# A change to a kernel

A Trainium2 kernel in raw Bass. Each change is traced through the code before it is run; then its result is given, and at the end why.

## The inputs

From the reference program:

~~~python
D_MODEL = 1024
BATCH = 1
SEQ = 256
DEPTH = 2
SC_WIDTH = D_MODEL // 2
SC_KERNEL = 3
MLA_HEADS = 8
MLA_NOPE = 64
MLA_ROPE = 32
MLA_V = 64
MLA_Q_RANK = 384
MLA_KV_RANK = 256
ROPE_BASE = 10000.0
Q_BLOCK = 128
IN_COLS = 3 * SC_WIDTH + MLA_Q_RANK + MLA_KV_RANK + MLA_ROPE
MIX_WIDTH = SC_WIDTH + MLA_HEADS * MLA_V
CONF_KERNEL = 31
CONF_WIDTH = D_MODEL
D_FF = 4 * D_MODEL
N_EVEN = (DEPTH + 1) // 2
N_ODD = DEPTH // 2
EPS = 1e-6
DEPTH_2 = 1
HEAD_DIM = 64
ROPE_THETA = 10000.0
NORM_EPS = 1e-6
NEG_INF = -1e30
DIFF_HEADS = 4
DIFF_V_DIM = 2 * HEAD_DIM
DIFF_WIDTH = DIFF_HEADS * DIFF_V_DIM
NSA_HEADS = 8
NSA_KV_GROUPS = 2
NSA_HEADS_PER_GROUP = NSA_HEADS // NSA_KV_GROUPS
NSA_WIDTH = NSA_HEADS * HEAD_DIM
KV_COLS = NSA_KV_GROUPS * HEAD_DIM
CMP_BLOCK = 32
CMP_STRIDE = 16
CMP_HIDDEN = 4 * HEAD_DIM
SLC_BLOCK = 64
SLC_TOPK = 16
WINDOW = 512
NSA_Q_BLOCK = 64
N_BRANCHES = 3
MIX_WIDTH_2 = DIFF_WIDTH + NSA_WIDTH
_drawn_inputs = setup_inputs
def setup_inputs(seed=0):
    out = dict(first_inputs(seed))
    for name, value in second_inputs(seed + 1).items():
        if name != "x":
            out[name + "_2"] = value
    return out
def setup_inputs(seed=0):
    import zlib
    import numpy as np
    out = dict(_drawn_inputs(seed))
    spreads = {}
    factors = {'even_q_norm': 8.0,
     'even_kv_norm': 7.534,
     'odd_b_pw1': 3.904,
     'odd_ln_b': 4.138,
     'lambda_q1_2': 200.0,
     'lambda_q2_2': 8.0,
     'lambda_k2_2': 8.0,
     'diff_subln_2': 3.244,
     'k_cmp_pos_2': 64.0,
     'v_cmp_pos_2': 4.585,
     'ffn_post_norm_2': 3.014,
     'lambda_k1_2': 8.0,
     'k_cmp_w1_2': 5.223,
     'k_cmp_w2_2': 5.025}
    for name, (base, spread) in spreads.items():
        noise = np.random.default_rng([zlib.crc32(name.encode()), seed]).standard_normal(out[name].shape)
        drawn = base * np.exp(spread * noise) if base else spread * noise
        out[name] = jnp.asarray(drawn.astype(out[name].dtype))
    for name, factor in factors.items():
        out[name] = (out[name] * factor).astype(out[name].dtype)
    return out
~~~

## The kernel

This version passes the check below. Parts that the changes do not touch are left out, as marked.

~~~python
from contextlib import ExitStack
import numpy as np
import concourse.bass as bass
from concourse import mybir
F32 = mybir.dt.float32
F32R = mybir.dt.float32r
BF16 = mybir.dt.bfloat16
I32 = mybir.dt.int32
ALU = mybir.AluOpType
ACT = mybir.ActivationFunctionType
AX = mybir.AxisListType.X
ds = bass.ds
P = 128
T = 256
M = T // P
D = 1024
KD = D // P
# ... lines 18 to 32 left out
HD = 64
DH = 4
LAM_INIT = 0.8 - 0.6 * float(np.exp(-0.3 * 0))
FF = 2816
FF_BLOCKS = FF // 256
PIECE = 2048
RING = 4
FF_RING = 3
C_ID, C_CAUSAL = 0, 128
# ... lines 42 to 45 left out
C_END = 632
# ... lines 47 to 52 left out
def shape_constants():
# ... lines 54 to 84 left out
    both = np.arange(FFT) < FFT - 2
    for i, (first, end) in enumerate(SPANS):
        at = tokens[i] - (first - CONV_PAD)
        inside = (at >= 0) & (at < FFT)
        c[:, C_FWD + i * P:C_FWD + (i + 1) * P] = np.where(inside[:, None], wave(is_sin, at), 0.0)
        at = tokens[i] - first
# ... lines 91 to 105 left out
FIRST = {}
_n = 0
for _name, _count in STAGES:
    FIRST[_name] = _n
# ... lines 110 to 115 left out
        self.eng, self.sem, self.count, self.turn, self.per = eng, sem, 0, None, 0
    def link(self, ins):
        self.count += 1
        ins.then_inc(self.sem, 1)
        self.eng.wait_ge(self.sem, self.count if self.turn is None else self.turn * self.per + self.count)
    def enter(self, turn, per):
        self.turn, self.per, self.at = turn, per, self.count
# ... lines 123 to 125 left out
        self.turn = None
def two_blocks(nc, a, out):
    with ExitStack() as ctx:
# ... lines 129 to 131 left out
        def S(name):
            if name not in sems:
                sems[name] = ctx.enter_context(nc.semaphore(name))
            return sems[name]
        raw = [sb(f"raw{i}", [P, PIECE]) for i in range(RING)]
        w_hi = [sb(f"w_hi{i}", [P, PIECE], F32R) for i in range(RING)]
        w_lo = [sb(f"w_lo{i}", [P, PIECE], F32R) for i in range(RING)]
        x = sb("x_res", [P, M, D])
        act_hl = sb("act_hl", [P, KD, 2 * T], F32R)
# ... lines 141 to 143 left out
        cst = sb("cst", [P, C_END])
# ... lines 145 to 148 left out
        ident = cst[:, C_ID:C_ID + P]
# ... lines 150 to 228 left out
        SCALE_LATER = (1, 3)
        junk = AR(0, M, D)
        gain_rows = AR(2048, P, p=KD)
        post_1, pre_1 = AR(4608, D), AR(7176, D)
        both_gains = (gain[0][:, :], AR(8200, D))
        gain_col = st[:, 176:176 + KD]
# ... lines 235 to 249 left out
        Z_GROUPS = ((0, 1), (1, 1), (2, 2), (4, 2), (6, 2))
# ... lines 251 to 262 left out
        ps = ctx.enter_context(nc.psum_tensor("ps", [P, 8, 512], F32))
        ACC, UP = 0, 4
# ... lines 265 to 268 left out
        def tall_out(bank, m, width=1024):
            return ps[:, bank + 2 * m:bank + 2 * m + 2, :].rearrange("p b n -> p (b n)")[:, 0:width]
        def turned(bank, k0, n):
            v = ps[:, bank:bank + 4, :].rearrange("p b (h t) -> p (b h) t", h=2)
            return v[:, k0:k0 + n, :]
        TILE_STEP = (4, 4)
        TILE_LOWS = sum(KD // n for n in TILE_STEP)
        def z_bank(k):
            return ps[:, UP + k % 4, T * (k // 4):T * (k // 4) + T]
        def turned_tile(bank, m, j):
            return ps[:, bank + 2 * m + j, :].rearrange("p (k t) -> p k t", k=4)
        def turned_part(bank, m, k0, n):
            return turned_tile(bank, m, k0 // 4)[:, k0 % 4:k0 % 4 + n, :]
        def score_bank(u):
            return UP if u < DH else ACC + 2 - 2 * (u % 2)
        def kcv_of(par, part):
            return kcv[64 * par:64 * par + 64, :, part, 0:256]
        def turned_windows(par):
            return ps[64 * par:64 * par + 64, ACC + 2:ACC + 4, :].rearrange("p a (i q) -> p a i q", q=2)[:, :, :, par]
        pos_cols = col[:, 0, VC["kpos"]:VC["kpos"] + 32].rearrange("p (a j) -> p a j", a=2)
# ... lines 289 to 300 left out
        piece = {}
# ... lines 302 to 319 left out
        for c, (n0, n) in enumerate(W2C):
            for j in range(4):
                k0, kn, c0, cn = (4 * (j % 2), 4, n0 + 512 * (j // 2), 512) if c == 2 else (2 * j, 2, n0, n)
# ... lines 323 to 328 left out
        def back(n):
            return RING if n < FIRST["ffn"] + FF_RING else FF_RING
# ... lines 331 to 341 left out
        def pv(tile, n):
            k, w = piece[n][0:2]
            return tile[slot_of(n)][:, 0:k * w].rearrange("p (k n) -> p k n", k=k)
        with nc.Block() as block:
            @block.sync
            def _(sp):
                def load(n):
                    k, w, srcs = piece[n]
                    if n >= back(n):
                        sp.wait_ge(S("w_split"), n - back(n) + 1)
                    dst = pv(raw, n)
                    for i, src in enumerate(srcs):
                        part = w // len(srcs)
                        sp.dma_start(dst[:, :, i * part:(i + 1) * part], src).then_inc(S(f"landed{slot_of(n)}"), 16)
                def load_gain(s, src):
                    if s >= 4:
                        sp.wait_ge(S("gain_used"), max(s, 6) - 3)
                    sp.dma_start(gain[s % 4][:, :], src.partition_broadcast(P)).then_inc(S(f"gain{s % 4}"), 16)
# ... lines 360 to 371 stand in the diff
                    sp.dma_start(dst, src).then_inc(S(sem), 16)
                small(cst[:, P:C_END], a["shape_constants"][:, P:C_END])
                for name, src in (("ln_g", a["odd_ln_g"][0]), ("ln_b", a["odd_ln_b"][0])):
                    n = src.shape[0] // P
                    small(rows[VC[name]:VC[name] + n, 0, :], src.rearrange("(k p) -> k p", p=P), "rows_in")
                small(rows[VC["sc"]:VC["sc"] + 12, 0, :], a["even_sc_kernel"][0].rearrange("t (c p) -> (t c) p", p=P),
                      "rows_in")
                for name, src in (("kpos", a["k_cmp_pos_2"][0]), ("vpos", a["v_cmp_pos_2"][0])):
                    small(rows[VC[name]:VC[name] + 16, 0, :], src.rearrange("(j q) d -> j (q d)", q=2), "rows_in")
                sp.dma_start(posi[:, :], a["positions"][0].rearrange("(m p) -> p m", p=P),
                              allow_slow_non_contiguous=True).then_inc(S("small"), 16)
                sp.dma_start(subln, a["diff_subln_2"][0].rearrange("(p o) -> p o", o=1),
                              allow_slow_non_contiguous=True).then_inc(S("small"), 16)
# ... lines 385 to 399 left out
                def load_in_loop(n, i, per, src, cols=None):
                    slot = n % RING if per == 4 else (n - FIRST["ffn"]) % FF_RING
                    sp.wait_ge(S("w_split"), i * per + (n - (RING if per == 4 else FF_RING) + 1))
# ... lines 403 to 405 left out
                    sp.dma_start(dst, src).then_inc(S(f"landed{slot}"), 16)
                def load_conv():
# ... lines 408 to 414 left out
                    sp.wait_ge(S("bias_zero"), 1)
# ... lines 416 to 448 left out
                f0 = FIRST["ffn"]
# ... lines 450 to 457 left out
                sp.wait_ge(S("pe_piece"), f0)
                load_gain(11, gains[11])
                n = N_PIECES - 1
                sp.wait_ge(S("w_split"), n - FF_RING + 1)
                sp.dma_start(raw[slot_of(n)][:, :].rearrange("p (k n) -> p k n", k=2),
                             w_down[:, 2 * FF_BLOCKS - 2:2 * FF_BLOCKS, :]).then_inc(S(f"landed{slot_of(n)}"), 16)
                for m in range(M):
                    for h in range(2):
                        sp.wait_ge(S("x_new"), 4 * 5 + 2 * m + h + 1)
                        sp.dma_start(out[0, m * P:(m + 1) * P, 512 * h:512 * h + 512], x[:, m, 512 * h:512 * h + 512])\
                            .then_inc(S("stored"), 16)
                sp.wait_ge(S("stored"), 16 * 2 * M)
            @block.gpsimd
            def _(gp):
                me = Steps(gp, S("pool_step"))
                cursor = [0]
                def hi(n):
                    gp.wait_ge(S(f"landed{slot_of(n)}"), landed_at(n))
                    if n >= back(n):
                        gp.wait_ge(S("pe_piece"), n - back(n) + 1)
                    w = width_of(n)
                    gp.tensor_scalar(w_hi[slot_of(n)][:, 0:w], raw[slot_of(n)][:, 0:w], 1.0, 0.0,
                                     ALU.mult, ALU.add).then_inc(S("w_hi"), 1)
                def hi_until(n):
                    while cursor[0] <= min(n, N_PIECES - 1):
                        hi(cursor[0])
                        cursor[0] += 1
                def hi_in_loop(n, turn, per):
                    each = landed_at(n + per) - landed_at(n)
                    gp.wait_ge(S(f"landed{slot_of(n)}"), turn * each + landed_at(n))
                    gp.wait_ge(S("pe_piece"), turn * per + (n - back(n) + 1))
# ... lines 489 to 503 stand in the diff
                    gp.wait_ge(S("ssq"), squares[0])
                    h = sums[:, 2 * m:2 * m + 1]
                    me.link(gp.tensor_scalar(h, h, sums[:, 2 * m + 1:2 * m + 2], eps, ALU.add, ALU.add))
                    gp.tensor_tensor(dst[:, m:m + 1], h, mhalf[:, 0:1], ALU.pow).then_inc(S("rstd"), 1)
                def next_eps(m):
# ... lines 509 to 511 left out
                    me.link(gp.tensor_scalar(h, h, ssx[:, 2 * m + 1:2 * m + 2], EPS, ALU.add, ALU.add))
# ... lines 513 to 520 left out
                def boundary(s, last):
# ... lines 522 to 524 left out
                    if s in SCALE_LATER:
# ... lines 526 to 529 left out
                        gp.wait_ge(S("w_hi"), cursor[0])
# ... lines 531 to 534 left out
                    if s == 4:
                        cursor[0] = last + 3
                        gp.wait_ge(S("w_hi"), cursor[0])
# ... lines 538 to 540 left out
                    else:
                        hi_until(last + 2)
                        row_rsqrt(rs_post, ssh, 1, eps[1])
                        row_rsqrt(rs_pre, ssx, 1)
                        cursor[0] = min(last + 4, FIRST["ffn"] + 2) + 1
                        gp.wait_ge(S("w_hi"), cursor[0])
                def first_rsqrt(m):
                    gp.wait_ge(S("first_sq"), 2 * m + 2)
# ... lines 549 to 562 stand in the diff
                me.link(gp.tensor_tensor(ss4, ss4, eps4, ALU.add))
                gp.tensor_tensor(rs4, ss4, mhalf[:, 0:4], ALU.pow).then_inc(S("lat_rstd"), 1)
                gp.wait_ge(S("first_rows"), 1)
                for i, (gate, row) in enumerate(((gate_b, first_row), (gate_c, first_row_2))):
                    gp.wait_ge(S("wide_read"), 2 * i + 2)
# ... lines 568 to 571 left out
                def mlp(n0, s):
# ... lines 573 to 576 left out
                    gp.wait_ge(S("w_hi"), cursor[0])
# ... lines 578 to 583 left out
                gp.wait_ge(S("w_hi"), cursor[0])
                boundary(1, FIRST["mlp0"] - 1)
                mlp(FIRST["mlp0"], 0)
                gp.wait_ge(S("w_hi"), cursor[0])
# ... lines 588 to 620 left out
                me.link(gp.tensor_scalar(ss8, ss8, 1.0 / P, EPS, ALU.mult, ALU.add))
                me.link(gp.tensor_tensor(rs8, ss8, mhalf, ALU.pow))
                for i in range(8):
                    ins = gp.tensor_scalar(od[:, i, :], od[:, i, :], rs8[:, i:i + 1], None, ALU.mult)
                ins.then_inc(S("o_normed"), 1)
                cursor[0] = FIRST["w_out_2"] + 4
# ... lines 627 to 633 stand in the diff
                        each = 32 if (q - f0 - 2) % 3 < 2 else 16
                        gp.wait_ge(S(f"landed{slot_of(q)}"), i * each + base)
                        gp.wait_ge(S("pe_piece"), i * 3 + (q - FF_RING + 1))
                        gp.sem_inc(S("pool_turn"), 1)
                        gp.tensor_scalar(w_hi[slot_of(q)][:, :], raw[slot_of(q)][:, :], 1.0, 0.0,
                                         ALU.mult, ALU.add).then_inc(S("w_hi"), 1)
                cursor[0] = f0 + 3 * (FF_BLOCKS - 1)
                hi_until(N_PIECES)
# ... lines 642 to 644 left out
            def _(dve):
                me = Steps(dve, S("dve_step"))
                link = me.link
                tt, stt, tsc = dve.tensor_tensor, dve.scalar_tensor_tensor, dve.tensor_scalar
                cursor = [0]
                def lo(n, turn=0, per=0):
                    w = width_of(n)
                    dve.wait_ge(S("w_hi"), turn * per + n + 1)
                    tt(w_lo[slot_of(n)][:, 0:w], raw[slot_of(n)][:, 0:w],
                       w_hi[slot_of(n)][:, 0:w].bitcast(F32), ALU.subtract).then_inc(S("w_split"), 1)
# ... lines 655 to 658 left out
                def lo_half(n, half):
# ... lines 660 to 662 left out
                    dve.wait_ge(S("w_hi"), n + 1)
# ... lines 664 to 670 left out
                def piece_done(n, turn=0, per=0):
                    dve.wait_ge(S("pe_piece"), turn * per + n + 1)
                def act_lo(src, k0, n, count, scale=1.0):
                    dve.wait_ge(S("act_hi"), count)
                    dst, high = act_hl[:, k0:k0 + n, T:2 * T], act_hl[:, k0:k0 + n, 0:T].bitcast(F32)
                    if scale == 1.0:
                        tt(dst, src, high, ALU.subtract).then_inc(S("act_lo"), 1)
                    else:
                        stt(dst, src, scale, high, ALU.mult, ALU.subtract).then_inc(S("act_lo"), 1)
                norms, rsts, outs, ssqs = [0], [0], [0], [0]
                his = [0]
# ... lines 682 to 699 left out
                def pre_tile_1(g):
                    dve.wait_ge(S(f"gain{g % 4}"), 16 * (g // 4 + 1))
                    stt(pre_1, x[:, 1, :], rs_pre[:, 1:2], gain[g % 4][:, :], ALU.mult, ALU.mult).then_inc(S("pre_1"), 1)
# ... lines 703 to 709 left out
                def add_pre_half(s, h):
                    dve.wait_ge(S("gained_1"), 2 * SCALE_LATER.index(s) + h + 1)
# ... lines 712 to 740 left out
                def low_half(m, bank, k0):
                    n = TILE_STEP[m]
                    his[0] += 1
                    dve.wait_ge(S("act_hi"), his[0])
                    k = slice(k0, k0 + n)
                    tt(act_hl[:, k, T + m * P:T + (m + 1) * P], turned_part(bank, m, k0, n),
                       act_hl[:, k, m * P:(m + 1) * P].bitcast(F32), ALU.subtract).then_inc(S("act_lo"), 1)
# ... lines 748 to 750 left out
                def boundary_later(s, last):
                    g, at, base = norms[0], SCALE_LATER.index(s), ssqs[0]
# ... lines 753 to 757 left out
                    dve.wait_ge(S("ssq"), base + 3)
# ... lines 759 to 761 left out
                    dve.wait_ge(S("ssq"), base + 4)
# ... lines 763 to 797 left out
                def rope(dst, src, cos, sin, ta, tb, half):
                    idx = (slice(None),) * (len(dst.shape) - 1)
                    first, second = idx + (slice(0, half),), idx + (slice(half, 2 * half),)
# ... lines 801 to 803 left out
                    return tt(dst, ta, tb, ALU.add)
                def first_lo_half(n, j):
                    dve.wait_ge(S("w_hi" if j else "front_hi"), n + 1)
                    c = slice(1024 * j, 1024 * j + 1024)
                    ins = tt(w_lo[n][:, c], raw[n][:, c], w_hi[n][:, c].bitcast(F32), ALU.subtract)
                    if j:
# ... lines 810 to 822 stand in the diff
                for m in range(M):
                    first_low(m, 0)
                first_lo_half(0, 0)
                first_lo_half(0, 1)
                for m in range(M):
                    first_low(m, 4)
                first_lo_half(1, 0)
                first_lo_half(1, 1)
                norms[0] = 1
                dve.sem_inc(S("gain_used"), 1)
                lo_until(2)
                dve.wait_ge(S("cols"), 1)
                dve.tensor_copy(col[:, 0, 0:VROWS], ps[:, ACC + 3, 0:VROWS]).then_inc(S("cols_read"), 1)
# ... lines 836 to 844 left out
                dve.wait_ge(S("small"), 16 * 12)
# ... lines 846 to 849 left out
                for i, quarter in enumerate((0.25, 0.0)):
                    turns = rt[:, 2 + i:3 + i, 0:32].rearrange("p o (m f) -> p (o m) f", m=2)
# ... lines 852 to 891 left out
                for i, (k, n) in enumerate(((0, 2), (2, 2), (4, 1))):
                    dve.wait_ge(S("lat_hi"), i + 1)
                    tt(hl2[:, k:k + n, T:2 * T], turned(ACC, k, n), hl2[:, k:k + n, 0:T].bitcast(F32),
                       ALU.subtract).then_inc(S("lat_lo"), 1)
# ... lines 896 to 1061 left out
                def silu(g):
                    k0, kn = Z_GROUPS[g]
# ... lines 1064 to 1066 left out
                def z_low(g):
                    k0, kn = Z_GROUPS[g]
# ... lines 1069 to 1179 left out
                def compressed_shift():
# ... lines 1181 to 1189 left out
                    tt(pcv, pcv, cmx.unsqueeze(2).to_broadcast([P, 16, 15]), ALU.subtract).then_inc(S("cshift"), 1)
# ... lines 1191 to 1233 left out
                for j in range(2):
                    his[0] += 1
                    dve.wait_ge(S("act_hi"), his[0])
                    stt(act_hl[:, 2 * j:2 * j + 2, T:2 * T], turned(ACC + 2, 2 * j, 2), subln,
                        act_hl[:, 2 * j:2 * j + 2, 0:T].bitcast(F32), ALU.mult, ALU.subtract).then_inc(S("act_lo"), 1)
# ... lines 1239 to 1244 left out
                f0 = FIRST["ffn"]
# ... lines 1246 to 1280 left out
            @block.scalar
            def _(act):
                me = Steps(act, S("act_step"))
                link = me.link
# ... lines 1285 to 1291 stand in the diff
                his = [0]
                def piece_done(n, turn=0, per=0):
                    act.wait_ge(S("pe_piece"), turn * per + n + 1)
                def act_high(src, k0, n, scale=1.0):
                    f(act_hl[:, k0:k0 + n, 0:T], src, ACT.Copy, scale=scale).then_inc(S("act_hi"), 1)
# ... lines 1297 to 1303 stand in the diff
                squares = [0]
                def square(m, src, total, at=0):
                    squares[0] += 1
                    f(junk[:, m, at:at + src.shape[1]], src, ACT.Square, scale=1.0 / D ** 0.5, accum_out=total)\
# ... lines 1308 to 1321 left out
                def high_tile(m, bank):
                    n = TILE_STEP[m]
                    for k0 in range(0, KD, n):
                        turns[0] += 1
                        act.wait_ge(S("turned"), turns[0])
                        f(act_hl[:, k0:k0 + n, m * P:(m + 1) * P], turned_part(bank, m, k0, n), ACT.Copy)\
                            .then_inc(S("act_hi"), 1)
# ... lines 1329 to 1361 left out
                def high_of_turned(bank, pairs):
                    for j in range(pairs):
                        turns[0] += 1
                        act.wait_ge(S("turned"), turns[0])
                        act_high(turned(bank, 2 * j, 2), 2 * j, 2)
                def first_square(m):
                    act.wait_ge(S(f"x_in{m}"), 16)
                    for h in range(2):
                        c = slice(512 * h, 512 * h + 512)
                        f(junk[:, m, c], x[:, m, c], ACT.Square, scale=1.0 / D ** 0.5,
                          accum_out=ssx[:, 2 * m + h:2 * m + h + 1]).then_inc(S("first_sq"), 1)
                def first_high(m, k0):
                    act.wait_ge(S("turned"), 2 * m + k0 // 4 + 1)
# ... lines 1375 to 1386 stand in the diff
                    piece_done(W_IN_WIDE[b] + 1)
                    for j in range(2):
                        if b:
                            act.wait_ge(S("wide_read"), 2 * b - 1 + j)
                        f(ctmp[:, 2 * j:2 * j + 2, :], ps[:, UP + 2 * j:UP + 2 * j + 2, T:2 * T], ACT.Copy)\
# ... lines 1392 to 1405 left out
                for c0, c1, i in ((0, QR, 0), (QR, QR + KVR, 2)):
                    for m in range(M):
                        f(lat[:, m, c0:c1], ps[:, ACC + 2 * m + i // 2, 0:c1 - c0], ACT.Square,
                          scale=1.0 / (c1 - c0) ** 0.5, accum_out=ss4[:, i + m:i + m + 1]).then_inc(S("lat_ssq"), 1)
# ... lines 1410 to 1415 left out
                for i, (k, n) in enumerate(((0, 2), (2, 2), (4, 1))):
                    act.wait_ge(S("lat_turned"), i + 1)
                    f(hl2[:, k:k + n, 0:T], turned(ACC, k, n), ACT.Copy).then_inc(S("lat_hi"), 1)
# ... lines 1419 to 1423 left out
                for m in range(M):
                    src = tall_out(ACC, m, NH * QKD).rearrange("p (h d) -> p h d", h=NH)[:, :, 0:NOPE]
                    f(qf[:, m, :, 0:NOPE], src, ACT.Copy).then_inc(S("q_nope"), 1)
# ... lines 1427 to 1430 left out
                f(kf[:, 0, :, 0:NOPE], kv_0[:, :, 0:NOPE], ACT.Copy).then_inc(S("kv_0"), 1)
                def queries_copied(j):
                    act.wait_ge(S("q_turned"), j + 1)
                    f(qT[0:QKD, 2 * j:2 * j + 2, :], ps[0:QKD, ACC + j, :].rearrange("p (h t) -> p h t", h=2),
                      ACT.Copy, scale=float(QKD) ** -0.5).then_inc(S("qT"), 1)
                for j in range(3):
                    queries_copied(j)
                def pair_out(h, sem, bank, k0):
                    act.wait_ge(S(sem), h + 1)
                    act_high(ps[:, bank, 0:T].unsqueeze(1), k0, 1)
                def prob_turned(h):
                    act.wait_ge(S("probs_turned"), h + 1)
                    if h >= 4:
                        act.wait_ge(S("pv"), h // 2 - 1)
# ... lines 1445 to 1542 left out
                def z_tanh(g):
                    k0, kn = Z_GROUPS[g]
# ... lines 1545 to 1547 left out
                def z_high(g):
                    k0, kn = Z_GROUPS[g]
# ... lines 1550 to 1597 left out
                for j in range(4):
                    act.wait_ge(S("dqk_turned"), j + 1)
                    f(dqkT[:, 2 * j:2 * j + 2, :], ps[:, UP + j, :].rearrange("p (h t) -> p h t", h=2), ACT.Copy,
                      scale=HD ** -0.5 if j < 2 else 1.0).then_inc(S("dqkT"), 1)
                hi(n + 14)
                def hidden_out():
                    piece_done(FIRST["cmp"] + 3)
                    f(hpre, ps[0:67, ACC, :].rearrange("p (a n) -> p a n", a=2), ACT.Copy).then_inc(S("hpre"), 1)
                def queries_turned(swap):
                    for j in range(2):
                        act.wait_ge(S("nq_turned"), 2 * swap + j + 1)
                        f((nqT, nqT_swap)[swap][:, 2 * j:2 * j + 2, :], ps[:, ACC + 2 + j, :].rearrange("p (h t) -> p h t", h=2), ACT.Copy,
                          scale=HD ** -0.5).then_inc(S("nqT"), 1)
                def diff_out(u):
                    act.wait_ge(S("att_out"), u + 1)
                    scale = [rinv[u % 4][:, 2 * m:2 * m + 1] for m in range(M)]
# ... lines 1614 to 1631 left out
                def probs_turned(u):
# ... lines 1633 to 1637 left out
                    if u < DH:
                        f(pt2[u % 2][:, 0, :], ps[:, UP + 2, 0:384], ACT.Copy).then_inc(S("att_pT"), 1)
                    else:
                        f(pt2[(u - DH) % 4], ps[:, 4:6, 0:384], ACT.Copy).then_inc(S("att_pT"), 1)
# ... lines 1642 to 1653 left out
                f(hid_th, ps[:, ACC + 1, 0:120], ACT.Tanh, scale=0.5).then_inc(S("hid_tanh"), 1)
# ... lines 1655 to 1679 left out
                for j in range(2):
                    turns[0] += 1
                    act.wait_ge(S("turned"), turns[0])
# ... lines 1683 to 1691 left out
                f0 = FIRST["ffn"]
                def gate_half(i, turn):
                    for j in range(2):
# ... lines 1695 to 1700 left out
                        f(htmp[:, 2 * j:2 * j + 2, :], ps[:, UP + 2 * j:UP + 2 * j + 2, T:2 * T], ACT.Copy)\
                            .then_inc(S("ff_half"), 1)
                    act.wait_ge(S("ff_sum"), 2 * i + 1)
                    if turn is not None:
                        act.wait_ge(S("ff_hidden"), i)
                    f(esum, gsum, ACT.Tanh, scale=0.5).then_inc(S("ff_tanh"), 1)
                def ff_hi(i, dst=hl2):
# ... lines 1708 to 1714 stand in the diff
                    ff_hi(i + 1)
                gate_half(FF_BLOCKS - 1, FF_BLOCKS - 2)
                ff_hi(FF_BLOCKS - 1, act_hl)
                for m in range(M):
# ... lines 1719 to 1721 left out
            def _(pe):
                def mm(o, l, r, start, stop):
                    return pe.matmul(o, l, r, start=start, stop=stop, skip_group_check=True)
                def turn(o, src):
                    return pe.transpose(o, src, ident[0:src.shape[0], 0:src.shape[0]])
                def keep_warm(bank, n):
                    for _ in range(n):
                        mm(ps[:, bank, :], mask_id[:, :], mask_neg[:, :].unsqueeze(1).to_broadcast([P, 4, P]), True, True)
                def arrived(n, turn_=0, per=0):
                    pe.wait_ge(S("w_split"), turn_ * per + n + 1)
                def pv_hl(tile, n):
                    return tile[slot_of(n)][:, :].rearrange("p (k n) -> p k n", k=4)
                def piece_of(tile, n):
                    return tile[slot_of(n)][:, :].rearrange("p (k n) -> p k n", k=8)
                def wide(n, bank, lhs_k0, moving, first, last, k, cols, turn_=0, per=0, read=None, out=False):
                    wh = w_hi[slot_of(n)][:, 0:k * cols].rearrange("p (k n) -> p k n", k=k)
                    wl = w_lo[slot_of(n)][:, 0:k * cols].rearrange("p (k n) -> p k n", k=k)
                    width = moving.shape[2]
                    for c0 in range(0, cols // P, 2):
                        if read:
                            pe.wait_ge(S(read[0]), read[1 + c0 // 2])
                        for part in range(2):
                            if c0 == 0:
                                pe.wait_ge(S("w_hi" if part == 0 else "w_split"), turn_ * per + n + 1)
# ... lines 1746 to 1756 left out
                    ins.then_inc(S("pe_piece"), 1)
                def tall(n, bank, lhs, lhs_k0, first, last, k, cols, turn_=0, per=0, tiles=range(M), free=True, half=None, apart=2, split=512, low_last=False, k_waits=None):
                    if low_last:
                        pe.wait_ge(S("w_hi"), n + 1)
                    else:
                        arrived(n, turn_, per)
                    wh = w_hi[slot_of(n)][:, 0:k * cols].rearrange("p (k n) -> p k n", k=k)
                    wl = w_lo[slot_of(n)][:, 0:k * cols].rearrange("p (k n) -> p k n", k=k)
                    for parts in ((0, 2), (1,)) if low_last else ((0, 1, 2),):
                        if parts == (1,):
                            arrived(n, turn_, per)
                        for kk in range(k):
                            if k_waits:
                                need_lows(k_waits[kk])
# ... lines 1771 to 1781 left out
                    if free:
                        ins.then_inc(S("pe_piece"), 1)
# ... lines 1784 to 1798 left out
                normed, lows = [0], [0]
                def turn_half(bank, m, j):
# ... lines 1801 to 1804 left out
                    ins.then_inc(S("turned"), 1)
# ... lines 1806 to 1810 left out
                def by_tile(v, m):
                    return v.rearrange("p (a t) -> p a t", a=2)[:, :, m * P:(m + 1) * P]
                def wide_by_tile(n, turn_bank, out=False, halves_between=False):
                    def low_part(piece_, toks, cs):
                        h, wl = piece_ - n, pv_hl(w_lo, piece_)
# ... lines 1816 to 1820 left out
                    for m in range(M):
# ... lines 1822 to 1826 left out
                        for h in range(2):
                            pe.wait_ge(S("w_hi"), n + h + 1)
                            wh = pv_hl(w_hi, n + h)
# ... lines 1830 to 1838 left out
                    for c in range(4):
                        low_part(n, slice(0, T), (c,))
                        ins = low_part(n + 1, slice(0, T), (c,))
                        if c == 3:
                            ins.then_inc(S("pe_piece"), 2)
                        if out and c == 1:
                            ins.then_inc(S("front_out"), 1)
                def turn_normed():
                    for k in range(KD):
                        for m in range(M):
# ... lines 1849 to 1856 left out
                            if m == 1 and k in (4, 6):
                                for b in (range(3) if k == 4 else (3,)):
                                    mm(ps[:, ACC + b, :], sel[:, b % 2, :], bias_pw2, True, False)
                            if m == 0 and k >= 4:
                                pe.wait_ge(S("z_odd" if k % 2 else "z"), k // 2 - 1)
                            ins = turn(z_bank(k)[:, m * P:(m + 1) * P], nrm[:, m, k * P:(k + 1) * P])
                        ins.then_inc(S("z_turned"), 1)
                    normed[0] += 2
# ... lines 1865 to 1904 stand in the diff
                    if j == 1:
                        pe.wait_ge(S("rstd"), 2)
                        for m in range(M):
                            mm(ps[:, ACC + 2 * m + 1, 320:320 + P], rs_pre[:, m:m + 1].to_broadcast([P, P]), ident,
                               False, True)
                for b in (1, 2):
                    for h in range(2):
                        wide(W_IN_WIDE[b] + h, UP, 4 * h, act_hl, h == 0, h == 1, 4, 512,
# ... lines 1913 to 1962 left out
                def probs_times_v(p):
# ... lines 1964 to 1973 left out
                    ins.then_inc(S("pv"), 1)
# ... lines 1975 to 2005 left out
                tall_by_tile(FIRST["w_out"] + 1, [(act_hl, 2), (act_hl, 4), (act_hl, 6)],
                             waits=[("act_lo", lows[0] + 4), None, ("act_lo", lows[0] + 6)], turn_bank=TURN_BANK[1])
# ... lines 2008 to 2040 left out
                def pw_part(n, h, m, bank, parts, by_lows=False, first=False):
                    wh, wl = pv_hl(w_hi, n), pv_hl(w_lo, n)
# ... lines 2043 to 2386 left out
                f0 = FIRST["ffn"]
# ... lines 2388 to 2427 left out
~~~

## The check

Each version is built for the chip and then run in the instruction-level simulator with its race detector on. The run must end, and the outputs must be finite and agree with the reference within bounds. A version can fail by a data race, a semaphore race, a deadlock, NaN or inf, wrong values, a read of memory that it has not written, or a refusal by the build. The simulator fills memory that was never written with NaN and refuses most reads of bytes that still belong to an earlier tile.

## Change 1, to the kernel above

~~~diff
--- before.py
+++ after.py
@@ -360,12 +360,17 @@
                 gains = [a["sandwich_gains"][i, j, :] for i in range(2) for j in range(4)] + [
                     a["attn_pre_norm_2"][0, :], a["attn_post_norm_2"][0, :],
                     a["ffn_pre_norm_2"][0, :], a["ffn_post_norm_2"][0, :]]
-                for m in range(M):
+                def load_x(m):
                     sp.dma_start(x[:, m, :], a["x"][0, m * P:(m + 1) * P, :]).then_inc(S(f"x_in{m}"), 16)
-                for n in range(2):
-                    for j in range(2):
-                        sp.dma_start(pv(raw, n)[:, 2 * j:2 * j + 2, :], piece[n][2][0][:, 2 * j:2 * j + 2, :])\
-                            .then_inc(S(f"landed{n}" if j else f"front_landed{n}"), 16)
+                def load_half(n, j):
+                    sp.dma_start(pv(raw, n)[:, 2 * j:2 * j + 2, :], piece[n][2][0][:, 2 * j:2 * j + 2, :])\
+                        .then_inc(S(f"landed{n}" if j else f"front_landed{n}"), 16)
+                load_x(0)
+                load_half(0, 0)
+                load_x(1)
+                load_half(0, 1)
+                for j in range(2):
+                    load_half(1, j)
                 for n in range(2, 4):
                     load(n)
                 def small(dst, src, sem="small"):
@@ -489,15 +494,17 @@
                     gp.sem_inc(S("pool_turn"), 1)
                     gp.tensor_scalar(w_hi[slot_of(n)][:, :], raw[slot_of(n)][:, :], 1.0, 0.0,
                                      ALU.mult, ALU.add).then_inc(S("w_hi"), 1)
-                def hi_half(n, j):
-                    gp.wait_ge(S(f"landed{n}" if j else f"front_landed{n}"), 16)
+                def first_piece_half(j):
+                    gp.wait_ge(S("landed0" if j else "front_landed0"), 16)
                     c = slice(1024 * j, 1024 * j + 1024)
-                    ins = gp.tensor_scalar(w_hi[n][:, c], raw[n][:, c], 1.0, 0.0, ALU.mult, ALU.add)
+                    ins = gp.tensor_scalar(w_hi[0][:, c], raw[0][:, c], 1.0, 0.0, ALU.mult, ALU.add)
                     ins.then_inc(S("w_hi" if j else "front_hi"), 1)
-                    cursor[0] = n + 1
                 gp.memset(mask_id[:, :], 0.0)
                 gp.memset(mask_neg[:, :], 0.0).then_inc(S("blank"), 1)
                 me.link(gp.memset(mhalf, -0.5))
+                me.link(gp.memset(ident, 0.0))
+                gp.affine_select(out=ident, in_=ident, pattern=[[-1, P]], compare_op=ALU.not_equal, fill=1.0, base=0,
+                                 channel_multiplier=1).then_inc(S("identity"), 1)
                 squares = [0]
                 def row_rsqrt(dst, sums, m, eps=EPS):
                     squares[0] += 2
@@ -549,14 +556,14 @@
                     h = ssx[:, 2 * m:2 * m + 1]
                     me.link(gp.tensor_scalar(h, h, ssx[:, 2 * m + 1:2 * m + 2], EPS, ALU.add, ALU.add))
                     gp.tensor_tensor(rs_pre[:, m:m + 1], h, mhalf[:, 0:1], ALU.pow).then_inc(S("rstd"), 1)
-                for n in range(2):
-                    for j in range(2):
-                        hi_half(n, j)
-                hi_until(3)
+                for j in range(2):
+                    first_piece_half(j)
                 for m in range(M):
                     first_rsqrt(m)
                 means = ssx.rearrange("p (m h) -> p m h", m=M)[:, :, 0].unsqueeze(1).to_broadcast([P, 2, M])
                 me.link(gp.tensor_scalar(eps4.rearrange("p (a m) -> p a m", a=2), means, EPS, None, ALU.mult))
+                cursor[0] = FIRST["w_in_tall"] + 2
+                gp.wait_ge(S("w_hi"), cursor[0])
                 hi_until(FIRST["w_in_tall"] + 2)
                 cursor[0] = FIRST["mlp0"]
                 gp.wait_ge(S("lat_ssq"), 4)
@@ -627,7 +634,8 @@
                 gp.wait_ge(S("w_hi"), cursor[0])
                 f0 = FIRST["ffn"]
                 boundary(5, f0 - 1)
-                with gp.Fori(0, FF_BLOCKS - 2) as i:
+                gp.wait_ge(S("w_hi"), f0 + 6)
+                with gp.Fori(1, FF_BLOCKS - 2) as i:
                     for j in range(3):
                         q = f0 + 3 + j
                         base = landed_at(q)
@@ -810,13 +818,15 @@
                         ins.then_inc(S("w_split"), 1)
                     cursor[0] = n + 1
                 def first_low(m, k0):
-                    his[0] += 1
-                    dve.wait_ge(S("act_hi"), his[0])
-                    for k in range(k0, k0 + TILE_STEP[m]):
+                    for k in range(k0, k0 + 4):
+                        if k % 2 == 0:
+                            his[0] += 1
+                            dve.wait_ge(S("act_hi"), his[0])
                         ins = stt(act_hl[:, k, T + m * P:T + (m + 1) * P], turned_part(ACC, m, k, 1)[:, 0, :],
                                   gain_col[:, k:k + 1], act_hl[:, k, m * P:(m + 1) * P].bitcast(F32),
                                   ALU.mult, ALU.subtract)
-                    ins.then_inc(S("act_lo"), 1)
+                        if k % 2:
+                            ins.then_inc(S("act_lo"), 1)
                 dve.wait_ge(S("gain_turned"), 1)
                 dve.tensor_copy(gain_col, ps[:, UP + 2, 0:KD]).then_inc(S("gain_col"), 1)
                 dve.wait_ge(S("gain_col"), 1)
@@ -1285,7 +1295,6 @@
                 f = act.activation
                 def small(dst, src, sem="small"):
                     act.dma_start(dst, src).then_inc(S(sem), 16)
-                small(cst[:, 0:P], a["shape_constants"][:, 0:P], "cst_in")
                 small(gain_rows, a["sandwich_gains"][0, 0, :].rearrange("(k p) -> k p", p=P), "gain0")
                 act.wait_ge(S("pool_step"), 1)
                 f(st[:, 171:172], mhalf[:, 0:1], ACT.Square)
@@ -1297,7 +1306,8 @@
                 turns, outs = [0], [0]
                 def hi(n):
                     act.wait_ge(S(f"landed{slot_of(n)}"), landed_at(n))
-                    act.wait_ge(S("pe_piece"), n - back(n) + 1)
+                    if n >= back(n):
+                        act.wait_ge(S("pe_piece"), n - back(n) + 1)
                     act.wait_ge(S("w_hi"), n)
                     w = width_of(n)
                     f(w_hi[slot_of(n)][:, 0:w], raw[slot_of(n)][:, 0:w], ACT.Copy).then_inc(S("w_hi"), 1)
@@ -1375,12 +1385,22 @@
                     for k in range(k0, k0 + 4):
                         ins = f(act_hl[:, k, m * P:(m + 1) * P], turned_part(ACC, m, k, 1)[:, 0, :], ACT.Copy,
                                 scale=gain_col[:, k:k + 1])
-                    ins.then_inc(S("act_hi"), 1)
+                        if k % 2:
+                            ins.then_inc(S("act_hi"), 1)
+                def second_piece_half(j):
+                    act.wait_ge(S("landed1" if j else "front_landed1"), 16)
+                    act.wait_ge(S("w_hi" if j else "front_hi"), 1)
+                    c = slice(1024 * j, 1024 * j + 1024)
+                    f(w_hi[1][:, c], raw[1][:, c], ACT.Copy).then_inc(S("w_hi" if j else "front_hi"), 1)
                 act.wait_ge(S("gain_col"), 1)
                 for k0 in (0, 4):
                     for m in range(M):
                         first_high(m, k0)
                 turns[0] = 4
+                second_piece_half(0)
+                second_piece_half(1)
+                hi(2)
+                hi(3)
                 for m in range(M):
                     first_square(m)
                 def wide_half(b):
@@ -1708,7 +1728,10 @@
                     act.wait_ge(S("ff_hidden"), i + 1)
                     f(dst[:, 0:2, 0:T], hb[:, 0:2, :], ACT.Copy, scale=0.5).then_inc(S("ff_hi"), 1)
                 gate_half(0, None)
+                hi(f0 + 3)
                 ff_hi(0)
+                hi(f0 + 4)
+                hi(f0 + 5)
                 with act.Fori(0, FF_BLOCKS - 2) as i:
                     gate_half(i + 1, i)
                     piece_done(f0 + 4, i, 3)
@@ -1865,40 +1888,53 @@
                 def need_lows(n):
                     pe.wait_ge(S("act_lo"), n)
                 pe.wait_ge(S("blank"), 1)
-                keep_warm(UP + 3, 10)
-                pe.wait_ge(S("cst_in"), 16)
-                pe.wait_ge(S("gain0"), 16)
-                turn(ps[:, UP + 2, 0:KD], gain_rows).then_inc(S("gain_turned"), 1)
-                for m in range(M):
+                def turn_x(m, j):
                     pe.wait_ge(S(f"x_in{m}"), 16)
-                    for k in range(KD):
-                        ins = turn(turned_tile(ACC, m, k // 4)[:, k % 4, :], x[:, m, k * P:(k + 1) * P])
-                        if k % 4 == 3:
-                            ins.then_inc(S("turned"), 1)
-                    keep_warm(UP + 3, 3)
+                    for k in range(4 * j, 4 * j + 4):
+                        ins = turn(turned_tile(ACC, m, j)[:, k % 4, :], x[:, m, k * P:(k + 1) * P])
+                    ins.then_inc(S("turned"), 1)
                 def turn_rows():
                     pe.wait_ge(S("rows_in"), 16 * 5)
                     turn(ps[:, ACC + 3, 0:VROWS], rows[0:VROWS, 0, :]).then_inc(S("cols"), 1)
                 n = W_IN_WIDE[0]
-                for h in range(2):
-                    wh, wl = pv_hl(w_hi, n + h), pv_hl(w_lo, n + h)
-                    for kk in range(4):
-                        k = 4 * h + kk
-                        pe.wait_ge(S("front_hi" if kk < 2 else "w_hi"), h + 1)
-                        for m in range(M):
-                            need_lows(lows[0] + 2 * h + m + 1)
-                            for c in range(4):
-                                mm(by_tile(ps[:, UP + c, :], m), wh[:, kk, c * P:(c + 1) * P],
-                                   by_tile(act_hl[:, k, :], m), m == 0 and k == 0, False)
-                    if h == 1:
-                        turn_rows()
+                def first_highs(h, kk, m):
+                    wh, k = pv_hl(w_hi, n + h), 4 * h + kk
+                    pe.wait_ge(S("front_hi" if kk < 2 else "w_hi"), h + 1)
+                    need_lows(lows[0] + 4 * h + 2 * m + kk // 2 + 1)
+                    for c in range(4):
+                        mm(by_tile(ps[:, UP + c, :], m), wh[:, kk, c * P:(c + 1) * P],
+                           by_tile(act_hl[:, k, :], m), m == 0 and k == 0, False)
+                def first_lows(h):
+                    wl = pv_hl(w_lo, n + h)
                     arrived(n + h)
                     for c in range(4):
                         for kk in range(4):
                             ins = mm(ps[:, UP + c, 0:T], wl[:, kk, c * P:(c + 1) * P], act_hl[:, 4 * h + kk, 0:T],
                                      False, h == 1 and kk == 3)
                     ins.then_inc(S("pe_piece"), 1)
-                lows[0] += TILE_LOWS
+                keep_warm(UP + 3, 8)
+                pe.wait_ge(S("identity"), 1)
+                turn_x(0, 0)
+                pe.wait_ge(S("gain0"), 16)
+                turn(ps[:, UP + 2, 0:KD], gain_rows).then_inc(S("gain_turned"), 1)
+                turn_x(0, 1)
+                keep_warm(UP + 3, 3)
+                turn_x(1, 0)
+                first_highs(0, 0, 0)
+                first_highs(0, 1, 0)
+                turn_x(1, 1)
+                first_highs(0, 0, 1)
+                first_highs(0, 1, 1)
+                for kk in (2, 3):
+                    for m in range(M):
+                        first_highs(0, kk, m)
+                first_lows(0)
+                for kk in range(4):
+                    for m in range(M):
+                        first_highs(1, kk, m)
+                turn_rows()
+                first_lows(1)
+                lows[0] += 2 * TILE_LOWS
                 pe.wait_ge(S("cols_read"), 1)
                 for j, (k, kn) in enumerate(TALL_K):
                     tall(FIRST["w_in_tall"] + j, ACC, act_hl, k, j == 0, j == 2, kn, A_COLS, split=QR)
~~~

### Trace

1. The diff, hunk by hunk.
- SP loads: `load_x` and `load_half` reorder the `x` and piece 0/1 DMAs; same semaphores `x_in0/1`, `front_landed0/1`, `landed0/1`.
- Pool: `first_piece_half` splits piece 0 only; `ident` is built by `memset` and `affine_select`, with new semaphore `identity`.
- Pool: cursor and a `w_hi` wait before `hi_until(FIRST["w_in_tall"] + 2)`.
- Pool FFN loop starts at 1, after `w_hi >= f0 + 6`.
- DVE `first_low`: `act_hi` and `act_lo` now step per pair of k.
- ScalarE: the identity DMA (`cst_in`) goes; `hi` gets a guard; `first_high` increments per pair; `second_piece_half`, `hi(2)`, `hi(3)` are added, then `hi(f0+3..f0+5)`.
- PE: start-up is reordered around `turn_x`, `first_highs`, `first_lows`; banks ACC..ACC+3 and UP..UP+3.

2. SP order. Each first-piece half still gives 16 to its own semaphore, with disjoint columns of `raw[0]` and `raw[1]`. The waits for `front_landed0`, `landed0`, `front_landed1`, `landed1` are all for 16. Totals are unchanged.

3. Who writes `ident`? `me.link(gp.memset(ident, 0.0))` completes before the select. The select evaluates p - j; where it is non-zero the 0.0 stays, and where it is zero the fill 1.0 lands, so the result is the identity. PE waits `pe.wait_ge(S("identity"), 1)` before the first transpose. SP's constant DMA covers `cst[:, P:C_END]`, so it does not overlap. GpSimd has both operands in SBUF, which is legal. ScalarE's `pool_step >= 1` is still met by the `mhalf` link, which remains first. Hidden users of `cst_in` or `ident` are not printed; the one printed `cst_in` wait is removed together with its DMA.

4. `w_hi` at the start. Pool gives `front_hi` 1 and `w_hi` 1. ScalarE waits `S("w_hi" if j else "front_hi"), 1` before each increment, so both reach 2 in order. `hi(2)` waits `w_hi >= 2` and `hi(3)` waits 3, giving 4. The new guard skips `pe_piece` for n < 4, correctly for the first use of slots 2 and 3.
The old code ran `hi_until(3)` and then `hi_until(FIRST["w_in_tall"] + 2)`; with three tall pieces after the two first wide ones, FIRST is 2. Pool then sets cursor 4, waits 4, and does piece 4. No two engines increment unordered.

5. Pair counts. ScalarE does (m,k0) = (0,0), (1,0), (0,4), (1,4), with two `act_hi` each, total 8. DVE follows the same sequence: `his` 1,2; 3,4; 5,6; 7,8. PE's formula `4 * h + 2 * m + kk // 2 + 1` gives 1 for (0,0,0), 2 for (h0, kk2, m0), 3 and 4 for m=1, and 5 to 8 for h=1. Each equals the DVE increment covering that pair. `lows[0] += 2 * TILE_LOWS` adds 2*4 = 8, matching; DVE's `his` is also 8. Later printed relative waits move with these counters.

6. Can the start-up cycle? PE raises `turned` to 1, 2, 3 before its first `first_highs`. ScalarE's (0,0) needs 1 and (1,0) needs 3; both are available. `gain_turned` comes before `turn_x(0, 1)`, so `gain_col` arrives. `first_highs(0,1,0)` needs only `act_lo` 1 and `front_hi` 1, then `turn_x(1, 1)` raises `turned` to 4. ScalarE's (0,4) needs 2 and (1,4) needs 4.
`first_lows(0)` needs `w_split` 1, from DVE after two `first_low` calls whose inputs are already made. Half 1 of the matmul needs `front_hi` 2, from ScalarE after all `first_high` calls. DVE's `first_lo_half(1, 0)` needs the same. Pool's row work waits `first_sq`, after ScalarE's `hi(3)`, which needs nothing from Pool beyond piece 0. No cycle.

7. PSUM accumulation. Only `m == 0 and k == 0` starts, on each bank UP+c; it clears the bits left by `keep_warm` and the gain transpose. Tile 1's columns are disjoint, so its first matmul overwrites, as the Trainium skill states for clear bits. DVE's gain read of UP+2 precedes `act_lo` 1, so that bank is free. `turn_x` writes ACC+2m+j, one bank per call; `turn_x(1,1)` uses ACC+3, which nobody reads then. `turn_rows` writes ACC+3 after `act_lo` 8, so both readers are finished.

8. Do ScalarE and DVE now read one bank together? After k=1, ScalarE increments and goes on to k=2,3 in bank ACC+2m+j, while DVE reads k=0,1 of that bank. Before, the increment came after k=3. The Trainium skill's PSUM page says ScalarE-read with VectorE-read in one bank and quadrant collides on hardware. Nothing orders these reads. The columns are the same and neither access writes, so it is not an ordinary read/write race. Whether the detector counts two reads as a bank conflict is not shown by any printed line. `turned_part` and `TILE_LOWS` are written to take steps below 4, that is, parts of a bank, which suggests but does not prove that such overlap is tolerated. This stays open as the main risk.

9. FFN. Piece kinds follow `(q - f0 - 2) % 3 < 2`: f0+2 and f0+3 feed block 1, f0+4 is the down piece of block 0, and f0+5 belongs to block 2. `hi(f0+3)` needs `pe_piece >= f0+1` and `w_hi >= f0+3`; `boundary(5)` leaves cursor f0+3. `hi(f0+4)` needs piece f0+1, which gate block 0 uses. `hi(f0+5)` needs piece f0+2, whose matmuls need banks read by `gate_half(0)`, already issued, and its low part from DVE, needed before block 1's gate in any case. The PE and DVE loop bodies are left out, but no printed wait makes f0+2 depend on `gate_half(1)`.

10. Pool loop: i = 0 would have covered f0+3..f0+5; ScalarE covers them, and `w_hi >= f0+6` orders the handover. At i=1, j=0 the waits are `each + base` and `pe_piece >= 3 + f0 + 1`, for piece f0+6. At i=8 it ends on f0+29; the cursor f0+30 agrees. `pool_turn` gets three fewer increments; no printed line waits on it. Each slot's next DMA waits `w_split`, which follows ScalarE's `w_hi`, so raw reuse is ordered.

11. Weighing. Counters, handovers and bank starts agree, and no certain fault appears. The riskiest new access is the two-reader overlap of step 8: as reads of unchanged data it cannot alter values in a run, but a strict bank check would name it as B. The accumulation risk is closed by the single start on `m == 0 and k == 0`. The forecast is a pass, with that conflict the main alternative.

Verdict before the run: it passes the check (chance of passing: 66 in 100).

### Result

The version failed with a data race.

~~~text
PsumBankConflict: PSUM bank conflict (core 0): DVE READ(ps) and the earlier Activation READ(ps) both use PSUM bank 0, partitions 0-31, and nothing orders them: the earlier instruction is Activation instruction #6 and engine DVE is only synchronized with Activation instructions through #4.
Prior Instruction I-1946 : ACT Activation out=[dt.float32r@act_hl_set+1536:[[4096, 128], [1, 128]]] in=[dt.float32@ps_set+384:[[4096, 128], [1, 128]], 0, dt.float32@st_set+179:[[192, 128], [1, 1]], 0] func=ActivationFunctionType.Copy  update:S[act_hi]++1
Current Instruction I-769 : DVE TensorScalarPtr wait:S[act_hi]>=1 out=[dt.float32r@act_hl_set+256:[[4096, 128], [1, 128]]] in=[dt.float32@ps_set:[[4096, 128], [1, 128]], dt.float32@st_set+176:[[192, 128], [1, 1]], dt.float32@act_hl_set:[[4096, 128], [1, 128]]] op0=AluOpType.mult reverse0=False op1=AluOpType.subtract reverse1=False apply_transpose=False is_tensor_scalar_addr=False is_scalar_tensor_tensor=True is_tensor_tensor_scan=False negate_second_output=False 
~~~

## Trying a fix

Step 8 found it. DVE instruction I-769 waits `act_hi >= 1` and reads `ps` bank 0 for k=0. ScalarE instruction I-1946, at `ps_set+384`, is k=3 of that bank, instruction #6, while DVE knows only #4. ScalarE must finish a bank before signalling; `act_lo` may stay per pair.

~~~diff
--- before.py
+++ after.py
@@ -819,8 +819,7 @@
                     cursor[0] = n + 1
                 def first_low(m, k0):
+                    his[0] += 1
+                    dve.wait_ge(S("act_hi"), his[0])
                     for k in range(k0, k0 + 4):
-                        if k % 2 == 0:
-                            his[0] += 1
-                            dve.wait_ge(S("act_hi"), his[0])
                         ins = stt(act_hl[:, k, T + m * P:T + (m + 1) * P], turned_part(ACC, m, k, 1)[:, 0, :],
                                   gain_col[:, k:k + 1], act_hl[:, k, m * P:(m + 1) * P].bitcast(F32),
@@ -1386,6 +1385,5 @@
                         ins = f(act_hl[:, k, m * P:(m + 1) * P], turned_part(ACC, m, k, 1)[:, 0, :], ACT.Copy,
                                 scale=gain_col[:, k:k + 1])
-                        if k % 2:
-                            ins.then_inc(S("act_hi"), 1)
+                    ins.then_inc(S("act_hi"), 1)
                 def second_piece_half(j):
                     act.wait_ge(S("landed1" if j else "front_landed1"), 16)
~~~

Each of the four `act_hi` increments now follows the last ScalarE read of its bank, so DVE enters only finished banks. `act_hi` and DVE's `his` end the start-up at 4, as in the passing kernel. `act_lo` still reaches 8, matching `need_lows` and `lows[0] += 2 * TILE_LOWS`. The wait adds no cycle, since `first_high` waits for nothing between its four reads of a bank. The risks left are hidden waits on `act_lo` or `pool_turn`, and the untested FFN handover. Chance of passing: 73 in 100.

The patched version passed the check.

The run confirms the cause: with one `act_hi` per bank the conflict is gone, and no second fault follows in the simulator; the patched version was not run on a chip. The patch cures the fault. It gives up the per-pair `act_hi` step and the overlap of both engines inside a bank, and keeps per-pair `act_lo`. "ScalarE must finish a bank before signalling" is stricter than the rule: ScalarE may signal each pair, as long as DVE's first read of the bank waits for the count that follows ScalarE's last read of it.

## Why change 1 failed

The rule is per bank and quadrant, two reads included, whatever columns they take; the Trainium skill's PSUM page states it. That page measures such a pair raising `PSUM_COLLISION` and returning wrong data, so a chip is exposed to harm whenever the reads overlap. Before the change the increment stood after the loop over four k, a whole bank, so ScalarE had left the bank when DVE entered.

The trace in hindsight. Step 8 found the exact pair and then left it open: "Whether the detector counts two reads as a bank conflict is not shown by any printed line." The check runs with its race detector on, and the PSUM page that the step cited includes ScalarE-read with VectorE-read. The step's "The columns are the same" is wrong too: ScalarE is on k = 2 and 3 while DVE is on k = 0 and 1, which are disjoint columns of one bank, and they collide all the same.

Its reassurance was also unfounded. `TILE_STEP = (4, 4)` makes `high_tile` and `low_half` signal once per four k, a whole bank of 4 x 128 columns. The printed code therefore showed whole-bank hand-over, not tolerated overlap.

Step 11 repeated the error with "as reads of unchanged data it cannot alter values in a run"; the PSUM page says colliding readers mostly get wrong data. It also ranked a hazard that no wait closes below a pass.

The counts in steps 4, 5, 6 and 10 recount correctly for the version traced: `act_lo` 1 to 8, and the Pool loop from f0+6 to f0+29. They show that each wait is met, not that ScalarE has left the bank when DVE enters it. The patched version keeps both and passed; its `act_hi` and `his` end the start-up at 4 instead of step 5's 8.

To carry over. When a semaphore step is cut below one PSUM bank, check whether the producer's next access and the consumer's first stay in that bank and quadrant; on trn2 a ScalarE read and a VectorE read there that nothing orders are a conflict even on disjoint columns.
